# Hybrid block: differential attention, state-space mixing and gated FFN, 256 tokens

A Trainium2 kernel in Tile, and a series of changes to it. Each change is traced through the code, then its result is given.

The kernel runs a list of `Block` objects in sequence, each multiplying a two-half token matrix by a weight matrix streamed in 128-row chunks through `raw` tiles and, once `late["ffn"]` is set, partly through `b8` tiles. Each weight chunk is split into float32r `hi` and `lo` parts, and the activations are split in the same way, so that several `T` matmuls per chunk accumulate in the four `acc` banks, to which `dn_alloc` adds the `side` and `side2` banks. While the blocks run, `pump` issues pieces of the preparation, state-space, attention and transpose tasks, which use the `side` and `side2` banks. Data dependencies and slot releases order the engines; where `pin[0]` is True, the wrappers `V`, `A` and `T` also keep each engine in program order. `state["cap"]` limits how far ahead the weight splits run at the end of `glu`, and around the end of `wo1` and the start of `ffn0`, where the transposed `zT` is produced.

## The inputs

The reference program's inputs, by name, type and shape:

~~~text
x: float32 [1, 256, 2048]
w_in: float32 [1, 2048, 8192]
lambda_q1: float32 [1, 64]
lambda_k1: float32 [1, 64]
lambda_q2: float32 [1, 64]
lambda_k2: float32 [1, 64]
subln_w: float32 [1, 128]
ssm_a_re: float32 [1, 64, 64]
ssm_a_im: float32 [1, 64, 64]
ssm_log_dt: float32 [1, 64]
ssm_b_re: float32 [1, 64, 64, 16]
ssm_b_im: float32 [1, 64, 64, 16]
ssm_c_re: float32 [1, 64, 16, 64]
ssm_c_im: float32 [1, 64, 16, 64]
ssm_d: float32 [1, 64, 16]
w_glu: float32 [1, 1024, 1024]
b_glu: float32 [1, 1024]
w_attn_branch: float32 [1, 1024, 2048]
w_ssm_branch: float32 [1, 1024, 2048]
w_out: float32 [1, 2048, 2048]
norm_mix_pre: float32 [1, 2048]
norm_mix_post: float32 [1, 2048]
w_ffn_gate: float32 [1, 2048, 5632]
w_ffn_up: float32 [1, 2048, 5632]
w_ffn_down: float32 [1, 5632, 2048]
norm_ffn_pre: float32 [1, 2048]
norm_ffn_post: float32 [1, 2048]
~~~

## The kernel

This version passes the check below. Parts that the changes do not touch are left out, as marked.

~~~python
import math
from contextlib import ExitStack
import concourse.bass as bass
import concourse.tile as tile
from concourse import mybir
from concourse.masks import make_identity
from concourse._compat import with_exitstack
F32 = mybir.dt.float32
F32R = mybir.dt.float32r
BF16 = mybir.dt.bfloat16
I32 = mybir.dt.int32
AF = mybir.ActivationFunctionType
ALU = mybir.AluOpType
AX = mybir.AxisListType
PSUM = bass.MemoryType.PSUM
P = 128
S = 256
DM = 2048
AW = 1024
DFF = 5632
NH = 8
NG = 8
EPS = 1e-6
LAM_INIT = 0.8 - 0.6 * math.exp(0.0)
BG, PL = 1.45, False
WARM = 26
WARM2 = 11
PIN = 1
GY = 0.1
DEBUG = {}
class InOrder:
    def __init__(self, tc, engine, pin):
        self.tc, self.engine, self.pin = tc, engine, pin
    def __getattr__(self, name):
        f = getattr(self.engine, name)
        def call(*a, **kw):
            ins = f(*a, **kw)
            return self.tc.keep_in_program_order(ins) if self.pin[0] else ins
        return call
class Block:
    def __init__(self, name, nk, load, lhs, evac, order=None, pre=None, post=None,
                 budget=0.0, pool_lo=False, alloc=None, mm=None, ensure=None, before=None):
        self.name, self.nk, self.load, self.lhs, self.evac = name, nk, load, lhs, evac
        self.order, self.pre, self.post, self.budget = order, pre, post, budget
        self.pool_lo, self.alloc, self.mm, self.ensure = pool_lo, alloc, mm, ensure
        self.before = before or {}
def bank_order(nk, head=1, tail=2):
    steps = []
    banks = [(t, c) for t in range(2) for c in range(2)]
    if head:
        steps.append([(k, t, c) for t, c in banks for k in range(head)])
    for k in range(head, nk - tail):
        steps.append([(k, t, c) for t, c in banks])
    if tail:
        steps.append([(k, t, c) for t, c in banks for k in range(nk - tail, nk)])
    return steps
def token_order(nk, head=0, tail=0):
    steps = []
    if head:
        for t in range(2):
            for k in range(head):
                steps.append([(k, t, c) for c in range(2)])
    else:
        steps.append([(0, t, c) for t in range(2) for c in range(2)])
        head = 1
    for k in range(head, nk - tail):
        steps.append([(k, t, c) for t in range(2) for c in range(2)])
    for t in range(2):
        if tail:
            for c in range(2):
                steps.append([(k, t, c) for k in range(nk - tail, nk)])
    return steps
@with_exitstack
def hybrid_block_kernel(
# ... lines 75 to 80 left out
):
    nc = tc.nc
    pin = [True]
    V, A, T = (InOrder(tc, e, pin) for e in (nc.vector, nc.scalar, nc.tensor))
    G = nc.gpsimd
    def dbg(name, ap):
        if name in DEBUG:
            d = DEBUG[name]
            nc.sync.dma_start(d, ap.bitcast(F32) if ap.dtype == F32R else ap)
# ... lines 90 to 92 left out
    const = ctx.enter_context(tc.tile_pool(name="const", bufs=1))
    tpool = ctx.enter_context(tc.tile_pool(name="tpool", bufs=2))
    b8 = ctx.enter_context(tc.tile_pool(name="b8", bufs=6))
    acc_pool = ctx.enter_context(tc.tile_pool(name="acc", bufs=4, space=PSUM))
    side_pool = ctx.enter_context(tc.tile_pool(name="side", bufs=2, space=PSUM))
    ring = ctx.enter_context(tc.tile_pool(name="ring", bufs=1))
    gap = ctx.enter_context(tc.tile_pool(name="gap", bufs=1))
    phase = ctx.enter_context(ExitStack())
    mixp = phase.enter_context(tc.tile_pool(name="mixp", bufs=1))
    late = {}
    uid = [0]
    def nm(s):
        uid[0] += 1
        return f"{s}_{uid[0]}"
    def side():
        return side_pool.tile([P, 512], F32, tag="side", name=nm("side"))
    def side2():
        return side_pool.tile([P, 2, 512], F32, tag="side2", name=nm("side2"), bufs=1)
    cyc = dict(n=0, t=None)
    def side4():
        cyc["n"] += 1
        if cyc["n"] % 4 == 3:
            cyc["t"] = side2()
        return side() if cyc["n"] % 4 in (1, 2) else cyc["t"][:, 1 if cyc["n"] % 4 == 0 else 0, :]
    def big8(dtype=F32, shape=(P, 2048)):
        return b8.tile(list(shape), dtype, tag="b8", name=nm("b8"))
    def small(shape, tag, dtype=F32, bufs=1, pool=None):
        return (pool or mixp).tile(list(shape), dtype, tag=tag, name=nm(tag), bufs=bufs)
    class Scratch:
        def __init__(self, pieces):
            self.t = pieces
            self.at = [0] * len(pieces)
            self.tags = {}
        def tile(self, shape, dtype=F32, tag=None, name=None, bufs=1):
            n = 1
            for d in shape[1:]:
                n *= d
            key = (tag, n)
            if tag is None or key not in self.tags:
                i = next(i for i, a in enumerate(self.at) if a + n <= self.t[i].shape[1])
                self.tags[key] = (i, self.at[i])
                self.at[i] += n
            i, a = self.tags[key]
            v = self.t[i][:shape[0], a:a + n]
            if len(shape) == 3:
                v = v.rearrange("p (a b) -> p a b", a=shape[1])
            return v
    ga = gap.tile([P, 2, 2, 1024], F32, name="ga")
    flat = []
    state = dict(loaded=0, split=0, cap=None)
    raws, his, los = {}, {}, {}
    def do_load(i):
        blk, k = flat[i]
        if late.get("ffn") and i % 8 in (4, 6):
            r = big8(shape=(P, 2, 1024))
            blk.load(k, r)
            raws[i], raws[i + 1] = r[:, 0, :], r[:, 1, :]
            return 2
        r = ring.tile([P, 1, 1024], F32, tag="raw", name=nm("raw"), bufs=4)
        blk.load(k, r)
        raws[i] = r[:, 0, :]
        return 1
    def do_split(i):
        blk, k = flat[i]
        if late and i % 5 >= 3:
            h = late["pool"].tile([P, 1024], F32R, tag="hi", name=nm("hi"), bufs=2)
            l = late["pool"].tile([P, 1024], F32R, tag="lo", name=nm("lo"), bufs=2)
        else:
            h = ring.tile([P, 1024], F32R, tag="hi", name=nm("hi"), bufs=3)
            l = ring.tile([P, 1024], F32R, tag="lo", name=nm("lo"), bufs=3)
        if i == 0:
            first_split(h, l, raws.pop(0))
            his[i], los[i] = h, l
            return
        if blk.ensure:
            blk.ensure(k)
        A.copy(h, raws[i])
        (G if blk.pool_lo and k % 4 == 3 else V).tensor_tensor(l, raws[i], h.bitcast(F32), op=ALU.subtract)
        his[i], los[i] = h, l
        del raws[i]
    def ensure(i):
        ahead = min(i + (4 if late else 2 if i else 1), len(flat) - 1)
        hi_i = ahead if state["cap"] is None else min(ahead, state["cap"])
        while state["loaded"] <= min(ahead + (8 if late.get("ffn") else 4), len(flat) - 1):
            state["loaded"] += do_load(state["loaded"])
        while state["split"] <= hi_i:
            do_split(state["split"])
            state["split"] += 1
    def cap(blk, n, start=False):
        state["cap"] = None if n is None else blk.base + n
        if start:
            pin[0] = True
    def unpin():
        pin[0] = False
    tasks = []
    def pump(budget):
        was, pin[0] = pin[0], False
        while budget > 0 and tasks:
            try:
                r = next(tasks[0][1])
                if r == "switch":
                    tasks.append(tasks.pop(0))
                else:
                    budget -= r
            except StopIteration:
                tasks.pop(0)
        pin[0] = was
        return budget
    carry = [0.0]
    def drain(name):
        while any(n == name for n, _ in tasks):
            try:
                if next(tasks[0][1]) == "switch":
                    tasks.append(tasks.pop(0))
            except StopIteration:
                tasks.pop(0)
    def run_block(blk, base):
        if blk.pre:
            blk.pre()
        accs = blk.alloc() if blk.alloc else {
            (t, c): acc_pool.tile([P, 512], F32, tag="acc", name=nm("acc"))
            for t in range(2) for c in range(2)}
        left = {}
        for st in blk.order:
            for k, t, c in st:
                left[(k, t, c)] = 1
        seen = {}
        total = {}
        for st in blk.order:
            for m in st:
                key = blk.akey(m) if hasattr(blk, "akey") else (m[1], m[2])
                total[key] = total.get(key, 0) + 1
        queued = []
        for n_st, st in enumerate(blk.order):
            if n_st in blk.before:
                blk.before[n_st]()
            ensure(base + max(m[0] for m in st))
            for m in st:
                k, t, c = m
# ... lines 232 to 261 left out
        if blk.post:
            blk.post()
    def load_std(w, col):
        def f(k, r):
            nc.sync.dma_start(
                r, w[k * P:(k + r.shape[1]) * P, col:col + 1024].rearrange("(a p) c -> p a c", p=P))
        return f
    ident = const.tile([P, P], F32, name="ident")
    make_identity(nc, ident)
    identb = const.tile([P, P], BF16, name="identb")
    maskb = const.tile([P, P], BF16, name="maskb")
    half = const.tile([P, 4], F32, name="half")
    G.memset(half, -0.5)
    def transpose(dst, src, rows=P):
        T.transpose(dst, src, ident[:rows, :rows])
    xT_h = tpool.tile([P, 16, S], F32R, tag="T16", name="xT_h")
    xT_l = tpool.tile([P, 16, S], F32R, tag="T16", name="xT_l")
    xn = [big8(), big8()]
    wrow = const.tile([16, P], F32, name="wrow")
    A.dma_start(wrow, norm_mix_pre[0].rearrange("(a p) -> a p", p=P))
    prow = const.tile([96, P], F32, name="prow")
    r0 = 0
    rows = []
    for ap, n in ((norm_ffn_pre[0].rearrange("(a p) -> a p", p=P), 16),
# ... lines 286 to 290 left out
        r0 += n
    def load_x(cb):
        for t in range(2):
            nc.sync.dma_start(xn[t][:, cb * 512:cb * 512 + 512],
                              x[t * P:(t + 1) * P, cb * 512:cb * 512 + 512])
    def load_x0(cc):
        for t in range(2):
            nc.sync.dma_start(xn[t][:, cc:cc + 256], x[t * P:(t + 1) * P, cc:cc + 256])
# ... lines 299 to 301 left out
    def warm_up(n):
        for _ in range(n):
            T.matmul(wps[:, :P], warm, warm, start=True, stop=True)
    wps = side()
    warm_up(WARM)
    wmix = const.tile([P, 16], F32, name="wmix")
# ... lines 308 to 310 left out
    par = const.tile([P, 96], F32, name="par")
    wffn, bglu, dT, are, aim = (par[:, a:b] for a, b in ((0, 16), (16, 24), (24, 32), (32, 64), (64, 96)))
    ssx = const.tile([P, 2, 4], F32, name="ssx")
    def x_transposes(kk):
        ps = side4()
        for j in range(2):
            for t in range(2):
                k = 2 * kk + j
                transpose(ps[:, j * S + t * P:j * S + t * P + P], xn[t][:, k * P:(k + 1) * P])
        return ps
    def x_hi(k, ps):
        c = k % 2 * S
        A.activation(xT_h[:, k, :], ps[:, c:c + S], AF.Identity, scale=wmix[:, k:k + 1])
    def x_lo(k, ps):
        c = k % 2 * S
        V.scalar_tensor_tensor(xT_l[:, k, :], ps[:, c:c + S], wmix[:, k:k + 1],
                               xT_h[:, k, :].bitcast(F32), op0=ALU.mult, op1=ALU.subtract)
    def x_piece(kk):
        ps = x_transposes(kk)
        for k in (2 * kk, 2 * kk + 1):
            x_hi(k, ps)
            x_lo(k, ps)
    def make_rstd(ss, n, tag, inv):
        ms = const.tile([P, n], F32, name=nm(tag + "m"))
        V.tensor_scalar(ms, ss, inv, EPS, op0=ALU.mult, op1=ALU.add)
        r = const.tile([P, n], F32, name=nm(tag))
        G.tensor_tensor(r, ms, half[:, :n], op=ALU.pow)
        return r
    hold = {}
    def x_norm(i):
        if 0 <= i < 8:
            t, cb = i % 2, i // 2
            tc.keep_in_program_order(A.activation(
                small([P, 512], "prob", bufs=3), xn[t][:, cb * 512:cb * 512 + 512], AF.Square,
                accum_out=ssx[:, t, cb:cb + 1]))
        if i == 7:
            tot = const.tile([P, 2], F32, name="ssxt")
            V.tensor_reduce(tot, ssx, axis=AX.X, op=ALU.add)
            hold["rstd"] = make_rstd(tot, 2, "rstdx", 1.0 / DM)
    def dve_exp(dst, src, n, pool):
        M = 12582912.0 + 127.0
        t = {k: pool.tile([P, n], F32, tag=f"ex{k}", name=nm("ex")) for k in "xkrp"}
# ... lines 353 to 362 left out
    def dve_sincos(s_out, c_out, th, n, pool):
        M = 12582912.0
        t = {k: pool.tile([P, n], F32, tag=f"sc{k}", name=nm("sc")) for k in "qnzsca"}
# ... lines 366 to 370 left out
        def trunc(v, bits):
            f = struct.unpack("<I", struct.pack("<f", v))[0]
            f &= ~((1 << (24 - bits)) - 1)
            return struct.unpack("<f", struct.pack("<I", f))[0]
# ... lines 375 to 407 left out
    def prep():
# ... lines 409 to 419 left out
        cn = [mixp.tile([P, NG, 64], F32, name=nm("cn")) for _ in range(2)]
        for t_, ap in zip(cn, (ssm_c_re, ssm_c_im)):
            G.dma_start(t_, ap[0].rearrange("(a g) h p -> (g h) a p", g=8))
        ldt = pp.tile([32, 2], F32, name="ldt")
        G.dma_start(ldt, ssm_log_dt[0].rearrange("(a g) -> a g", g=2))
        lamv = pp.tile([P, 4, 64], F32, name="lamv")
        for j, ap in enumerate((lambda_q1, lambda_k1, lambda_q2, lambda_k2)):
            G.dma_start(lamv[:, j, :], ap.partition_broadcast(P) if False else ap.broadcast_to([P, 64]))
        subw = const.tile([P, P], F32, name="subw")
# ... lines 429 to 433 left out
        ldx = pp.tile([32, 2, 64], F32, name="ldx")
# ... lines 435 to 437 left out
        e_in = pp.tile([P, 34], F32, name="e_in")
        V.tensor_copy(e_in[:, 0:32], ps[:, :32])
        lm = pp.tile([P, 2, 64], F32, name="lm")
        V.tensor_tensor(lm, lamv[:, 0:4:2, :], lamv[:, 1:4:2, :], op=ALU.mult)
        V.tensor_reduce(e_in[:, 32:34], lm, axis=AX.X, op=ALU.add)
        e1 = pp.tile([P, 34], F32, name="e1")
        dve_exp(e1, e_in, 34, pp)
        yield 2.0
        nlam = const.tile([P, 1], F32, name="nlam")
# ... lines 447 to 452 left out
        adt = pp.tile([P, 32], F32, name="adt")
        V.tensor_tensor(adt, are, dt, op=ALU.mult)
        rr = mixp.tile([P, 32], F32, name="rr")
# ... lines 456 to 458 left out
        th = pp.tile([P, 8, 32], F32, name="th")
# ... lines 460 to 463 left out
        sn = pp.tile([P, 8, 32], F32, name="sn")
        cs = pp.tile([P, 8, 32], F32, name="cs")
        fl = lambda t_: t_.rearrange("p a b -> p (a b)")
        yield from dve_sincos(fl(sn), fl(cs), fl(th), 256, pp)
        w = [pp.tile([P, 32], F32, name=nm("cw")) for _ in range(6)]
# ... lines 469 to 493 left out
        bb = [mixp.tile([P, 32, 16], F32, name=nm("bb")) for _ in range(2)]
        bc = lambda c_: c_.unsqueeze(1).broadcast_to([P, 16, 32])
        tmp = [pp.tile([P, 16, 32], F32, name=nm("bt")) for _ in range(2)]
# ... lines 497 to 502 left out
        for base in (0, 4):
            c_ = mixp.tile([P, 32, 16], F32, name=nm("tabc"))
            s_ = mixp.tile([P, 32, 16], F32, name=nm("tabs"))
            G.memset(c_[:, :, 0:1], 1.0)
            G.memset(s_[:, :, 0:1], 0.0)
            t1 = pp.tile([P, 32, 8], F32, tag="tt1", name=nm("tt1"))
            t2 = pp.tile([P, 32, 8], F32, tag="tt2", name=nm("tt2"))
# ... lines 510 to 524 left out
        for i in range(2):
            blkB.append([mixp.tile([P, 4, 32], F32, name=nm("blkB")) for _ in range(2)])
            blkC.append([mixp.tile([P, 4, 32], F32, name=nm("blkC")) for _ in range(2)])
# ... lines 528 to 547 left out
    def ssm():
# ... lines 549 to 561 left out
        def finish(g, bC, sre, sim):
            yp = side()
            for o, st in enumerate((sre, sim)):
                for j in range(4):
                    T.matmul(yp[32 * j:32 * j + 32, :S], bC[o][:, j, :], st[:, j, :],
                             start=(o == 0), stop=(o == 1), skip_group_check=True)
            V.scalar_tensor_tensor(uT[:, g, :], uT[:, g, :], dT[:, g:g + 1], yp[:, :S],
                                   op0=ALU.mult, op1=ALU.add)
# ... lines 570 to 599 left out
        def bu_mm(hf):
            uh, ul, bh, bl, _ = hold["grp"]
            bu = side2()
            for o in range(2):
                for bx, ux, n in ((bh, uh, 0), (bl, uh, 1), (bh, ul, 2)):
                    for jj in range(2):
                        j = 2 * hf + jj
                        rsl = slice(32 * j, 32 * j + 32)
                        T.matmul(bu[:, jj, o * S:(o + 1) * S], bx[rsl, o, :], ux[rsl, :],
                                 start=(o == 0 and n == 0), stop=(n == 2), skip_group_check=True)
            return bu
# ... lines 611 to 614 left out
        for hh in range(2 * NG):
# ... lines 616 to 622 left out
            if hf == 1 and g + 1 < NG:
                yield from group(g + 1)
            tA, tB, tC, tD = (small([P, 2, S], "ss" + n) for n in "ABCD")
            prr, pii = bu[:, :, 0:S], bu[:, :, S:2 * S]
            V.tensor_tensor(tA, prr, tcs, op=ALU.mult)
# ... lines 628 to 632 left out
            V.tensor_tensor(tD, prr, tss, op=ALU.mult)
            V.tensor_tensor(tC, tC, tD, op=ALU.subtract)
            yield 1.2
            if pend:
# ... lines 637 to 643 left out
            for jj in range(2):
                rb = hold["rr"][:, 2 * hh + jj:2 * hh + jj + 1].broadcast_to([P, S])
                V.tensor_tensor_scan(tB[:, jj, :], rb, tA[:, jj, :], 0.0, op0=ALU.mult, op1=ALU.add)
                V.tensor_tensor_scan(tD[:, jj, :], rb, tC[:, jj, :], 0.0, op0=ALU.mult, op1=ALU.add)
                yield 0.7
            if sre is None:
                sre = small([P, 4, S], "sre")
                sim = small([P, 4, S], "sim")
            V.tensor_tensor(tA, tB, tcs, op=ALU.mult)
            V.tensor_tensor(tC, tD, tss, op=ALU.mult)
            G.tensor_tensor(sre[:, 2 * hf:2 * hf + 2, :], tA, tC, op=ALU.subtract)
            yield 1.2
            V.tensor_tensor(tB, tB, tss, op=ALU.mult)
# ... lines 657 to 661 left out
        yield 2.5
        finish(*pend)
        y1h, y1l = big8(F32R, (P, 8, S)), big8(F32R, (P, 8, S))
        hold["y1"] = (y1h, y1l)
        yield 0.4
        for k in range(8):
            tc.keep_in_program_order(A.activation(uT[:, k, :], uT[:, k, :], AF.Gelu_apprx_tanh))
            yield GY
        tc.keep_in_program_order(A.activation(const.tile([P, 1], F32, name="presig"), half[:, :1], AF.Sigmoid))
        for k in range(8):
            tc.keep_in_program_order(A.copy(y1h[:, k, :], uT[:, k, :]))
            V.tensor_tensor(y1l[:, k, :], uT[:, k, :], y1h[:, k, :].bitcast(F32), op=ALU.subtract)
            yield 0.4
        dbg("yT", uT)
    def attn():
        q, k, v = hold["q"], hold["k"], hold["v"]
        yh = big8(F32R, (P, 8, S))
# ... lines 679 to 681 left out
        def s_qk(h):
            ps = side()
            for i, src in enumerate((q, k)):
                for t in range(2):
                    transpose(ps[:, i * S + t * P:i * S + t * P + P],
                              src[:, t * 1024 + h * P:t * 1024 + (h + 1) * P])
            qk = small([P, 2, S], "qk")
            A.copy(qk.rearrange("p a b -> p (a b)"), ps)
            live["qk", h] = qk
            yield 0.1
        off = (0, 256)
        def s_soft(h):
            qk = live.pop(("qk", h))
            ps = side2()
            sc = [ps[:, :, 0:P], ps[:, :, P:3 * P]]
            for t in range(2):
                n = (t + 1) * P
                for c in range(2):
                    cr = slice(64 * c, 64 * c + 64)
                    T.matmul(sc[t][:, c, :], qk[cr, 0, t * P:(t + 1) * P], qk[cr, 1, 0:n],
                             start=(t == 0), stop=False, skip_group_check=True)
            for t in range(2):
                for c in range(2):
                    T.matmul(sc[t][:, c, t * P:t * P + P], identb, maskb,
                             start=False, stop=(t == 1), skip_group_check=True)
            mx = small([P, 2, 2], "mx", bufs=2)
            for t in range(2):
                V.tensor_reduce(mx[:, t, :], sc[t], axis=AX.X, op=ALU.max)
            nmx = small([P, 2, 2], "nmx", bufs=2)
            V.tensor_scalar(nmx, mx, -0.125, None, op0=ALU.mult)
            yield 1.0
            sm = small([P, 2, 2], "sm", bufs=2)
            p_ = small([P, 768], "prob", bufs=3)
            for t in range(2):
                n = (t + 1) * P
# ... lines 717 to 723 left out
        def s_a(h):
            p_, sm = live["p", h], live.pop(("sm", h))
            rs = small([P, 2, 2], "rs", bufs=2)
            V.reciprocal(rs, sm)
            V.tensor_tensor(rs[:, :, 1], rs[:, :, 1], hold["nlam"].broadcast_to([P, 2]), op=ALU.mult)
            for t in range(2):
                n = (t + 1) * P
                p0, p1 = (p_[:, off[t] + c * n:off[t] + (c + 1) * n] for c in range(2))
                V.tensor_scalar(p1, p1, rs[:, t, 1:2], None, op0=ALU.mult)
                V.scalar_tensor_tensor(p0, p0, rs[:, t, 0:1], p1, op0=ALU.mult, op1=ALU.add)
            yield 0.9
        def s_at(h):
            p_ = live.pop(("p", h))
            ps = side()
            for i, (t, kt) in enumerate(((0, 0), (1, 0), (1, 1))):
                transpose(ps[:, i * P:(i + 1) * P], p_[:, off[t] + kt * P:off[t] + (kt + 1) * P])
            aT = small([P, 384], "aT", bufs=2)
            A.copy(aT, ps[:, :384])
            live["aT", h] = aT
            yield 0.1
# ... lines 744 to 761 left out
        def s_o(h):
            o, ro = live["o", h]
            for t in range(2):
                V.scalar_tensor_tensor(o[:, t, :], o[:, t, :], ro[:, t:t + 1], hold["subw"],
                                       op0=ALU.mult, op1=ALU.mult)
            yield 0.4
        def s_out(h):
            o, _ = live.pop(("o", h))
            ps = side()
            for t in range(2):
                transpose(ps[:, t * P:(t + 1) * P], o[:, t, :])
            A.copy(yh[:, h, :], ps[:, :S])
            V.tensor_tensor(yl[:, h, :], ps[:, :S], yh[:, h, :].bitcast(F32), op=ALU.subtract)
            yield 0.4
# ... lines 776 to 780 left out
    def lhs_of(th, tl):
        def f(k, t):
            return th[:, k, t * P:(t + 1) * P], tl[:, k, t * P:(t + 1) * P]
        return f
    eng = [0]
    def scaled_copy(dst, src, sc):
        eng[0] += 1
        if eng[0] % 4:
            A.activation(dst, src, AF.Copy, scale=sc)
        else:
            V.tensor_scalar(dst, src, sc, None, op0=ALU.mult)
    def proj_evac(name):
        def f(key, accs):
            t, c = key
            if name not in hold:
                hold[name] = big8()
            scaled_copy(hold[name][:, t * 1024 + c * 512:t * 1024 + c * 512 + 512], accs[key],
                        hold["rstd"][:, t:t + 1])
        return f
    lx = lhs_of(xT_h, xT_l)
    blocks = []
    def add(*a, **kw):
        b = Block(*a, **kw)
        if b.order is None:
            b.order = bank_order(b.nk)
        blocks.append(b)
        return b
    def first_split(h, l, raw):
        ps = x_transposes(0)
        warm_up(WARM2)
        lo, hi = slice(0, 512), slice(512, 1024)
        V.tensor_copy(h[:, lo], raw[:, lo])
        x_hi(0, ps)
        A.copy(h[:, hi], raw[:, hi])
        for cs in (lo, hi):
            V.tensor_tensor(l[:, cs], raw[:, cs], h[:, cs].bitcast(F32), op=ALU.subtract)
        x_lo(0, ps)
        x_hi(1, ps)
        x_lo(1, ps)
    xdone = [1]
    def x_ensure(k):
        while xdone[0] <= min(k // 2, 7):
            x_piece(xdone[0])
            xdone[0] += 1
        x_norm(k - 8)
    def first_load(k, r):
        if k == 0:
            for c in (0, 512):
                nc.sync.dma_start(r[:, 0, c:c + 512], w_in[0:P, 3072 + c:3584 + c])
            load_x0(256)
            return
        load_std(w_in, 3072)(k, r)
        if k in (1, 3, 6):
            load_x((1, 3, 6).index(k) + 1)
    tasks.append(("prep", prep()))
    add("ssm", 16, first_load, lx, proj_evac("u"), budget=1.2, ensure=x_ensure)
    def post_u():
        dbg("u", hold["u"])
        tasks.append(("s5", ssm()))
# ... lines 840 to 843 left out
    def post_v():
        tasks.append(("attn", attn()))
        hold["switch"] = True
    blocks[-1].post = post_v
    def ga_evac(half_):
        def f(key, accs):
            t, c = key
            scaled_copy(ga[:, t, half_, c * 512:c * 512 + 512], accs[key], hold["rstd"][:, t:t + 1])
        return f
    for hf in range(2):
        add(f"ga{hf}", 16, load_std(w_in, 4096 + 1024 * hf), lx, ga_evac(hf), budget=BG, pool_lo=PL)
    def wa_pre():
        drain("attn")
        for t in range(2):
            for hf in range(2):
                A.activation(ga[:, t, hf, :], ga[:, t, hf, :], AF.Sigmoid)
        dbg("ya_h", hold["ya"][0]); dbg("ya_l", hold["ya"][1])
    def lya(k, t):
        yh, yl = hold["ya"]
        return yh[:, k, t * P:(t + 1) * P], yl[:, k, t * P:(t + 1) * P]
    def wa_evac(hf):
        def f(key, accs):
            t, c = key
            d = ga[:, t, hf, c * 512:c * 512 + 512]
            V.tensor_tensor(d, accs[key], d, op=ALU.mult)
        return f
    for hf in range(2):
        add(f"wa{hf}", 8, load_std(w_wa, 1024 * hf), lya, wa_evac(hf), budget=BG, pool_lo=PL,
            pre=wa_pre if hf == 0 else None)
    def gs_evac(half_):
        def f(key, accs):
            t, c = key
            if ("gs", half_) not in hold:
                hold[("gs", half_)] = big8()
            A.activation(hold[("gs", half_)][:, t * 1024 + c * 512:t * 1024 + c * 512 + 512], accs[key],
                         AF.Sigmoid, scale=hold["rstd"][:, t:t + 1])
        return f
    for hf in range(2):
        add(f"gs{hf}", 16, load_std(w_in, 6144 + 1024 * hf), lx, gs_evac(hf), budget=BG, pool_lo=PL)
    def glu_pre():
        drain("s5")
        phase.close()
        late["pool"] = phase.enter_context(tc.tile_pool(name="late", bufs=1))
        hold["hT"] = late["pool"].tile([P, 44, S], F32, name="hT")
        hold["y2"] = (big8(F32R, (P, 8, S)), big8(F32R, (P, 8, S)))
    def glu_alloc():
        return [acc_pool.tile([P, 512], F32, tag="acc", name=nm("acc")) for _ in range(4)]
    def glu_mm(m, accs, h, l, first, last):
        k, mt, _ = m
        y1h, y1l = hold["y1"]
        ps = accs[mt // 2][:, (mt % 2) * S:(mt % 2) * S + S]
        ws = slice(mt * P, (mt + 1) * P)
        T.matmul(ps, h[:, ws], y1h[:, k, :], start=(first and mt % 2 == 0), stop=False, skip_group_check=True)
        T.matmul(ps, h[:, ws], y1l[:, k, :], start=False, stop=False, skip_group_check=True)
        T.matmul(ps, l[:, ws], y1h[:, k, :], start=False, stop=last, skip_group_check=True)
    def glu_evac(key, accs):
        mt = key[0]
        if mt % 2 == 0:
            return
        ks = slice(mt - 1, mt + 1)
        sg = hold["hT"][:, ks, :]
        for m in (0, 1):
            A.activation(sg[:, m, :], accs[mt // 2][:, m * S:m * S + S], AF.Sigmoid,
                         bias=bglu[:, mt - 1 + m:mt + m])
        V.tensor_tensor(sg, sg, hold["yT"][:, ks, :], op=ALU.mult)
        y2h, y2l = hold["y2"]
        A.copy(y2h[:, ks, :], sg)
        V.tensor_tensor(y2l[:, ks, :], sg, y2h[:, ks, :].bitcast(F32), op=ALU.subtract)
    add("glu", 8, load_std(w_glu, 0), None, glu_evac, mm=glu_mm, alloc=glu_alloc, pre=glu_pre,
        order=[[(k, mt, 0) for mt in range(8)] for k in range(6)]
        + [[(k, mt, 0) for mt in (2 * b, 2 * b + 1) for k in (6, 7)] for b in range(4)], budget=0.6,
        before={6: lambda: cap(glu, 10, True)})
    glu = blocks[-1]
    def ly2(k, t):
        yh, yl = hold["y2"]
        return yh[:, k, t * P:(t + 1) * P], yl[:, k, t * P:(t + 1) * P]
    def ws_evac(hf):
        def f(key, accs):
            t, c = key
            g = hold[("gs", hf)][:, t * 1024 + c * 512:t * 1024 + c * 512 + 512]
            d = ga[:, t, hf, c * 512:c * 512 + 512]
            V.tensor_tensor(g, accs[key], g, op=ALU.mult)
            V.tensor_tensor(d, d, g, op=ALU.add)
        return f
    mT = {}
    def m_transpose(hf):
        if not mT:
            mT["h"] = tpool.tile([P, 16, S], F32R, tag="T16", name="mT_h")
            mT["l"] = tpool.tile([P, 16, S], F32R, tag="T16", name="mT_l")
        for kk in range(4):
            ps = side4()
            for j in range(2):
                for t in range(2):
                    cc = (2 * kk + j) * P
                    transpose(ps[:, j * S + t * P:j * S + t * P + P], ga[:, t, hf, cc:cc + P])
            k0 = hf * 8 + 2 * kk
            A.copy(mT["h"][:, k0:k0 + 2, :].rearrange("p a b -> p (a b)"), ps)
            V.tensor_tensor(mT["l"][:, k0:k0 + 2, :].rearrange("p a b -> p (a b)"), ps,
                            mT["h"][:, k0:k0 + 2, :].rearrange("p a b -> p (a b)").bitcast(F32),
                            op=ALU.subtract)
            yield 0.6
    def ws_post(hf):
        def f():
            tasks.append((f"mt{hf}", m_transpose(hf)))
        return f
    for hf in range(2):
        add(f"ws{hf}", 8, load_std(w_ws, 1024 * hf), ly2, ws_evac(hf), budget=0.8, post=ws_post(hf),
            before={0: lambda: cap(glu, None), 1: unpin} if hf == 0 else None)
    def lm(k, t):
        return mT["h"][:, k, t * P:(t + 1) * P], mT["l"][:, k, t * P:(t + 1) * P]
    ssm_ = const.tile([P, 2, 4], F32, name="ssm_")
    ssh = const.tile([P, 2, 4], F32, name="ssh")
    hx = []
    wpost = []
    def wo_pre():
        drain("mt0")
        drain("mt1")
        w_ = big8()
        A.dma_start(w_, norm_mix_post.broadcast_to([P, DM]))
        wpost.append(w_)
        for t in range(2):
            h_ = big8()
            A.dma_start(h_, x[t * P:(t + 1) * P, :])
            hx.append(h_)
        hold["mix"] = [big8(), big8()]
    def wo_square(key, accs, hf):
        t, c = key
        A.activation(ga[:, 0, 0, 0:512], accs[key], AF.Square, accum_out=ssm_[:, t, 2 * hf + c:2 * hf + c + 1])
    def wo_scale(key, accs, hf):
        t, c = key
        cs = slice(hf * 1024 + c * 512, hf * 1024 + c * 512 + 512)
        V.tensor_tensor(hold["mix"][t][:, cs], accs[key], wpost[0][:, cs], op=ALU.mult)
    def wo_evac(hf):
        def f(key, accs):
            if hf == 1 and key == (1, 1):
                def rest():
                    wo_scale((1, 0), accs, 1)
                    wo_square(key, accs, 1)
                    norm_h(1)
                h_split(0, 0, rest)
                wo_scale(key, accs, 1)
                h_add(1, 0)
                return
            wo_square(key, accs, hf)
            if hf == 1 and key[1] == 1:
                norm_h(0)
            if (hf, key) != (1, (1, 0)):
                wo_scale(key, accs, hf)
            if hf == 1 and key[1] == 1:
                h_add(0, 0)
        return f
    zT = {}
    zs = {}
    rm = {}
    def norm_h(t):
        tot = const.tile([P, 1], F32, name=nm("mtot"))
        V.tensor_reduce(tot, ssm_[:, t, :], axis=AX.X, op=ALU.add)
        rm[t] = make_rstd(tot, 1, "rstdm", 1.0 / DM)
        if not zT:
            zT["h"] = tpool.tile([P, 16, S], F32R, tag="T16", name="zT_h")
            zT["l"] = tpool.tile([P, 16, S], F32R, tag="T16", name="zT_l")
    def h_add(t, cb):
        cs = slice(cb * 512, cb * 512 + 512)
        V.scalar_tensor_tensor(hx[t][:, cs], hold["mix"][t][:, cs], rm[t], hx[t][:, cs],
                               op0=ALU.mult, op1=ALU.add)
    def h_transpose(t, cb):
        ps = side4()
        for j in range(4):
            k = 4 * cb + j
            transpose(ps[:, j * P:(j + 1) * P], hx[t][:, k * P:(k + 1) * P])
        z = ga[:, 1, (t + 2 * cb) % 4 // 2, (t + 2 * cb) % 2 * 512:(t + 2 * cb) % 2 * 512 + 512].rearrange(
            "p (a b) -> p a b", a=4)
        V.tensor_tensor(z, ps.rearrange("p (a b) -> p a b", a=4),
                        wffn[:, 4 * cb:4 * cb + 4].unsqueeze(2).broadcast_to([P, 4, P]), op=ALU.mult)
        zs[t, cb] = z
    def h_split(t, cb, between=None):
        z = zs[t, cb]
        hi, lo = (zT[n][:, 4 * cb:4 * cb + 4, t * P:(t + 1) * P] for n in "hl")
        def split(a, b):
            A.copy(hi[:, a:b, :], z[:, a:b, :])
            V.tensor_tensor(lo[:, a:b, :], z[:, a:b, :], hi[:, a:b, :].bitcast(F32), op=ALU.subtract)
        if cb == 0:
            split(0, 1)
            if between:
                between()
            split(1, 4)
        else:
            split(0, 4)
    def h_piece(t, cb):
        h_transpose(t, cb)
        h_split(t, cb)
    def wo_post():
        hold["sc"] = big8()
    def h_square(t, cb):
        tc.keep_in_program_order(A.activation(
            hold["sc"][:, 1536:2048], hx[t][:, cb * 512:cb * 512 + 512], AF.Square,
            accum_out=ssh[:, t, cb:cb + 1]))
    def norm2():
        tot = const.tile([P, 2], F32, name="ssht")
        V.tensor_reduce(tot, ssh, axis=AX.X, op=ALU.add)
        hold["rstd2"] = make_rstd(tot, 2, "rstdh", 1.0 / DM)
        late["ffn"] = True
    add("wo0", 16, load_std(w_out, 0), lm, wo_evac(0), budget=0.6, pre=wo_pre)
    add("wo1", 16, load_std(w_out, 1024), lm, wo_evac(1), budget=0.6,
        order=token_order(16, tail=3)[:-2] + [[(13, 1, 0), (13, 1, 1)], [(14, 1, 0), (15, 1, 0)],
                                              [(14, 1, 1), (15, 1, 1)]],
        before={12: lambda: cap(wo1, 17, True), 13: lambda: cap(wo1, 17, True), 16: lambda: cap(wo1, 18), 17: lambda: h_transpose(0, 0)},
        post=wo_post)
    wo1 = blocks[-1]
    def lz(k, t):
        return zT["h"][:, k, t * P:(t + 1) * P], zT["l"][:, k, t * P:(t + 1) * P]
    def load_ffn(b):
        def f(k, r):
            for w, c0 in ((w_g, 0), (w_u, 512)):
                nc.sync.dma_start(r[:, :, c0:c0 + 512],
                                  w[k * P:(k + r.shape[1]) * P, b * 512:(b + 1) * 512].rearrange("(a p) c -> p a c", p=P))
        return f
    hid = {}
    wpost2 = []
    def ffn_evac(b):
        def f(key, accs):
            t, c = key
            if c == 0:
                return
            sg = hold["sc"][:, t * 512:t * 512 + 512]
            A.activation(sg, accs[(t, 0)], AF.Silu, scale=hold["rstd2"][:, t:t + 1])
            V.scalar_tensor_tensor(sg, accs[(t, 1)], hold["rstd2"][:, t:t + 1], sg,
                                   op0=ALU.mult, op1=ALU.mult)
            hid[(b, t)] = sg
            if t == 1:
                tasks.append((f"hid{b}", hid_t(b)))
        return f
    def hid_t(b):
        for t in range(2):
            ps = side4()
            sg = hid.pop((b, t))
            for j in range(4):
                transpose(ps[:, j * P:(j + 1) * P], sg[:, j * P:(j + 1) * P])
            A.copy(hold["hT"][:, 4 * b:4 * b + 4, t * P:(t + 1) * P], ps.rearrange("p (j q) -> p j q", j=4))
            yield 0.5
    NB = DFF // 512
    for b in range(NB):
        pre = None
        if b == 1:
            def pre():
                w_ = big8()
                A.dma_start(w_, norm_ffn_post.broadcast_to([P, DM]))
                wpost2.append(w_)
        add(f"ffn{b}", 16, load_ffn(b), lz, ffn_evac(b), budget=0.6, pre=pre,
            )
    blocks[-NB].order = token_order(16, head=4)[:8] + bank_order(16)[4:]
    def steps(*fs):
        def f():
            for g, *a in fs:
                g(*a)
        return f
    blocks[-NB].before = {
        0: steps((cap, wo1, 19)), 3: steps((h_piece, 1, 0)),
        4: steps((cap, wo1, 20), (h_add, 0, 1)),
        5: steps((cap, wo1, 21), (h_add, 1, 1), (h_piece, 0, 1)),
        6: steps((cap, wo1, 22), (h_add, 0, 2)),
        7: steps((cap, wo1, 23), (h_piece, 1, 1), (h_add, 1, 2)),
        8: steps((cap, wo1, None), (h_add, 0, 3)),
        9: steps((unpin,), (h_add, 1, 3), (h_piece, 0, 2), (h_square, 0, 0)),
        10: steps((h_piece, 1, 2), (h_square, 1, 0)),
        11: steps((h_square, 0, 1), ),
        12: steps((h_piece, 0, 3), (h_square, 1, 1)),
        13: steps((h_piece, 1, 3), (h_square, 0, 2)),
        14: steps((h_square, 1, 2), (h_square, 0, 3)),
        15: steps((h_square, 1, 3), (norm2,))}
    hs = {}
    def down_ensure(ci):
        if ci % 2:
            return
        k = ci // 2
        hh = small([P, S], "hTh", F32R, bufs=3, pool=late["pool"])
        hl = small([P, S], "hTl", F32R, bufs=3, pool=late["pool"])
        A.copy(hh, hold["hT"][:, k, :])
        V.tensor_tensor(hl, hold["hT"][:, k, :], hh.bitcast(F32), op=ALU.subtract)
        hs[k] = (hh, hl)
    def ldn(ci, t):
        hh, hl = hs[ci // 2]
        return hh[:, t * P:(t + 1) * P], hl[:, t * P:(t + 1) * P]
    def load_dn(ci, r):
        k, c0, n = ci // 2, ci % 2 * 1024, r.shape[1]
        nc.sync.dma_start(r.rearrange("p a c -> p (a c)"), w_d[k * P:(k + 1) * P, c0:c0 + 1024 * n])
    def dn_alloc():
        d = {}
        wide = side2()
        for t in range(2):
            for c in range(4):
                if c < 2:
                    d[(t, c)] = acc_pool.tile([P, 512], F32, tag="acc", name=nm("acc"))
                else:
                    d[(t, c)] = side() if t == 1 else wide[:, c - 2, :]
        return d
    ssf = const.tile([P, 2, 4], F32, name="ssf")
    def dn_evac(key, accs):
        t, c = key
        if key == (0, 0):
            hold["f"] = [tpool.tile([P, DM], F32, tag="T16", name=nm("f")) for _ in range(2)]
            pin[0] = True
        if key == (0, 2):
            return
        cs = (2, 3) if key == (0, 3) else (c,)
        for c_ in cs:
            A.activation(hold["sc"][:, 1536:2048], accs[(t, c_)], AF.Square, accum_out=ssf[:, t, c_:c_ + 1])
        if c == 3:
            tot = const.tile([P, 1], F32, name=nm("ftot"))
            V.tensor_reduce(tot, ssf[:, t, :], axis=AX.X, op=ALU.add)
            hold["rf", t] = make_rstd(tot, 1, "rstdf", 1.0 / DM)
        for c_ in cs:
            sl = slice(c_ * 512, c_ * 512 + 512)
            V.tensor_tensor(hold["f"][t][:, sl], accs[(t, c_)], wpost2[0][:, sl], op=ALU.mult)
# ... lines 1158 to 1166 left out
    def dn_finish(t, c0, n, eng=None):
        f, r, cs = hold["f"][t], hold["rf", t], slice(c0, c0 + n)
        if eng:
            A.activation(f[:, cs], f[:, cs], AF.Copy, scale=r)
            eng.tensor_tensor(hx[t][:, cs], f[:, cs], hx[t][:, cs], op=ALU.add)
        else:
            V.scalar_tensor_tensor(hx[t][:, cs], f[:, cs], r, hx[t][:, cs], op0=ALU.mult, op1=ALU.add)
        nc.sync.dma_start(out[t * P:(t + 1) * P, cs], hx[t][:, cs])
# ... lines 1175 to 1182 left out
    def dn_pre():
        for b in range(NB):
            drain(f"hid{b}")
# ... lines 1186 to 1193 left out
_INS = ['x', 'w_in', 'lambda_q1', 'lambda_k1', 'lambda_q2', 'lambda_k2', 'subln_w',
# ... lines 1195 to 1197 left out
_OUTS = [((1, 256, 2048), 'float32')]
def kernel(**inputs):
# ... lines 1200 to 1206 left out
    for name in _INS:
        a = _np.ascontiguousarray(inputs[name])
        arrays[f"in_{name}_dram"] = a
        args.append(nc.dram_tensor(f"in_{name}_dram", a.shape, _mybir.dt.from_np(a.dtype), kind="ExternalInput").ap())
    for i, (shape, dtype) in enumerate(_OUTS):
        dt = _mybir.dt.from_np(_np.dtype(dtype))
        args.append(nc.dram_tensor(f"out_{i}_dram", shape, dt, kind="ExternalOutput").ap())
# ... lines 1214 to 1219 left out
~~~

## The check

Each version is built for the chip and then run in the instruction-level simulator with its race detector on. The run must end, and the outputs must be finite and agree with the reference within bounds. A version can fail by a data race (a PSUM bank conflict among them), a semaphore race, a deadlock, NaN or inf, wrong values, a read of memory that it has not written, or a refusal by the build. The simulator fills memory that was never written with NaN and refuses most reads of bytes that still belong to an earlier tile. Tile gives a tile its slot at its first write; tiles of one tag take their slots in the order in which the code first writes them, while other ready work may be reordered; a deadlock over slots is found when the kernel is built.

## Change 1, to the kernel above

~~~diff
--- before.py
+++ after.py
@@ -22,11 +22,10 @@
 NG = 8
 EPS = 1e-6
 LAM_INIT = 0.8 - 0.6 * math.exp(0.0)
-BG, PL = 1.45, False
+BG, PL = 1.35, False
 WARM = 26
 WARM2 = 11
 PIN = 1
-GY = 0.1
 DEBUG = {}
 class InOrder:
     def __init__(self, tc, engine, pin):
@@ -178,12 +177,6 @@
         while state["split"] <= hi_i:
             do_split(state["split"])
             state["split"] += 1
-    def cap(blk, n, start=False):
-        state["cap"] = None if n is None else blk.base + n
-        if start:
-            pin[0] = True
-    def unpin():
-        pin[0] = False
     tasks = []
     def pump(budget):
         was, pin[0] = pin[0], False
@@ -665,11 +658,10 @@
         hold["y1"] = (y1h, y1l)
         yield 0.4
         for k in range(8):
-            tc.keep_in_program_order(A.activation(uT[:, k, :], uT[:, k, :], AF.Gelu_apprx_tanh))
-            yield GY
-        tc.keep_in_program_order(A.activation(const.tile([P, 1], F32, name="presig"), half[:, :1], AF.Sigmoid))
+            A.activation(uT[:, k, :], uT[:, k, :], AF.Gelu_apprx_tanh)
+            yield 0.1
         for k in range(8):
-            tc.keep_in_program_order(A.copy(y1h[:, k, :], uT[:, k, :]))
+            A.copy(y1h[:, k, :], uT[:, k, :])
             V.tensor_tensor(y1l[:, k, :], uT[:, k, :], y1h[:, k, :].bitcast(F32), op=ALU.subtract)
             yield 0.4
         dbg("yT", uT)
@@ -884,7 +876,6 @@
         drain("s5")
         phase.close()
         late["pool"] = phase.enter_context(tc.tile_pool(name="late", bufs=1))
-        hold["hT"] = late["pool"].tile([P, 44, S], F32, name="hT")
         hold["y2"] = (big8(F32R, (P, 8, S)), big8(F32R, (P, 8, S)))
     def glu_alloc():
         return [acc_pool.tile([P, 512], F32, tag="acc", name=nm("acc")) for _ in range(4)]
@@ -900,20 +891,17 @@
         mt = key[0]
         if mt % 2 == 0:
             return
-        ks = slice(mt - 1, mt + 1)
-        sg = hold["hT"][:, ks, :]
-        for m in (0, 1):
-            A.activation(sg[:, m, :], accs[mt // 2][:, m * S:m * S + S], AF.Sigmoid,
-                         bias=bglu[:, mt - 1 + m:mt + m])
-        V.tensor_tensor(sg, sg, hold["yT"][:, ks, :], op=ALU.mult)
-        y2h, y2l = hold["y2"]
-        A.copy(y2h[:, ks, :], sg)
-        V.tensor_tensor(y2l[:, ks, :], sg, y2h[:, ks, :].bitcast(F32), op=ALU.subtract)
+        for m in (mt - 1, mt):
+            ps = accs[m // 2][:, (m % 2) * S:(m % 2) * S + S]
+            sg = small([P, S], "glus", bufs=2, pool=late["pool"])
+            A.activation(sg, ps, AF.Sigmoid, bias=bglu[:, m:m + 1])
+            V.tensor_tensor(sg, sg, hold["yT"][:, m, :], op=ALU.mult)
+            y2h, y2l = hold["y2"]
+            A.copy(y2h[:, m, :], sg)
+            V.tensor_tensor(y2l[:, m, :], sg, y2h[:, m, :].bitcast(F32), op=ALU.subtract)
     add("glu", 8, load_std(w_glu, 0), None, glu_evac, mm=glu_mm, alloc=glu_alloc, pre=glu_pre,
         order=[[(k, mt, 0) for mt in range(8)] for k in range(6)]
-        + [[(k, mt, 0) for mt in (2 * b, 2 * b + 1) for k in (6, 7)] for b in range(4)], budget=0.6,
-        before={6: lambda: cap(glu, 10, True)})
-    glu = blocks[-1]
+        + [[(k, mt, 0) for mt in (2 * b, 2 * b + 1) for k in (6, 7)] for b in range(4)], budget=0.6)
     def ly2(k, t):
         yh, yl = hold["y2"]
         return yh[:, k, t * P:(t + 1) * P], yl[:, k, t * P:(t + 1) * P]
@@ -947,8 +935,7 @@
             tasks.append((f"mt{hf}", m_transpose(hf)))
         return f
     for hf in range(2):
-        add(f"ws{hf}", 8, load_std(w_ws, 1024 * hf), ly2, ws_evac(hf), budget=0.8, post=ws_post(hf),
-            before={0: lambda: cap(glu, None), 1: unpin} if hf == 0 else None)
+        add(f"ws{hf}", 8, load_std(w_ws, 1024 * hf), ly2, ws_evac(hf), budget=0.8, post=ws_post(hf))
     def lm(k, t):
         return mT["h"][:, k, t * P:(t + 1) * P], mT["l"][:, k, t * P:(t + 1) * P]
     ssm_ = const.tile([P, 2, 4], F32, name="ssm_")
@@ -1038,6 +1025,8 @@
         tc.keep_in_program_order(A.activation(
             hold["sc"][:, 1536:2048], hx[t][:, cb * 512:cb * 512 + 512], AF.Square,
             accum_out=ssh[:, t, cb:cb + 1]))
+    def unpin():
+        pin[0] = False
     def norm2():
         tot = const.tile([P, 2], F32, name="ssht")
         V.tensor_reduce(tot, ssh, axis=AX.X, op=ALU.add)
@@ -1047,9 +1036,13 @@
     add("wo1", 16, load_std(w_out, 1024), lm, wo_evac(1), budget=0.6,
         order=token_order(16, tail=3)[:-2] + [[(13, 1, 0), (13, 1, 1)], [(14, 1, 0), (15, 1, 0)],
                                               [(14, 1, 1), (15, 1, 1)]],
-        before={12: lambda: cap(wo1, 17, True), 13: lambda: cap(wo1, 17, True), 16: lambda: cap(wo1, 18), 17: lambda: h_transpose(0, 0)},
+        before={12: lambda: cap(1, True), 13: lambda: cap(1, True), 16: lambda: cap(2), 17: lambda: h_transpose(0, 0)},
         post=wo_post)
     wo1 = blocks[-1]
+    def cap(n, start=False):
+        state["cap"] = None if n is None else wo1.base + 16 + n
+        if start:
+            pin[0] = True
     def lz(k, t):
         return zT["h"][:, k, t * P:(t + 1) * P], zT["l"][:, k, t * P:(t + 1) * P]
     def load_ffn(b):
@@ -1065,6 +1058,8 @@
             t, c = key
             if c == 0:
                 return
+            if "hT" not in hold:
+                hold["hT"] = late["pool"].tile([P, 44, S], F32, name="hT")
             sg = hold["sc"][:, t * 512:t * 512 + 512]
             A.activation(sg, accs[(t, 0)], AF.Silu, scale=hold["rstd2"][:, t:t + 1])
             V.scalar_tensor_tensor(sg, accs[(t, 1)], hold["rstd2"][:, t:t + 1], sg,
@@ -1098,12 +1093,12 @@
                 g(*a)
         return f
     blocks[-NB].before = {
-        0: steps((cap, wo1, 19)), 3: steps((h_piece, 1, 0)),
-        4: steps((cap, wo1, 20), (h_add, 0, 1)),
-        5: steps((cap, wo1, 21), (h_add, 1, 1), (h_piece, 0, 1)),
-        6: steps((cap, wo1, 22), (h_add, 0, 2)),
-        7: steps((cap, wo1, 23), (h_piece, 1, 1), (h_add, 1, 2)),
-        8: steps((cap, wo1, None), (h_add, 0, 3)),
+        0: steps((cap, 3)), 3: steps((h_piece, 1, 0)),
+        4: steps((cap, 4), (h_add, 0, 1)),
+        5: steps((cap, 5), (h_add, 1, 1), (h_piece, 0, 1)),
+        6: steps((cap, 6), (h_add, 0, 2)),
+        7: steps((cap, 7), (h_piece, 1, 1), (h_add, 1, 2)),
+        8: steps((cap, None), (h_add, 0, 3)),
         9: steps((unpin,), (h_add, 1, 3), (h_piece, 0, 2), (h_square, 0, 0)),
         10: steps((h_piece, 1, 2), (h_square, 1, 0)),
         11: steps((h_square, 0, 1), ),
~~~

It drops the in-order gelu and copies, the early sigmoid and the `glu` split cap, gives `glu_evac` its own `glus` tiles, allocates `hT` at the first FFN evacuation, and lowers `BG`. Two things are to be checked: whether `hT` fits in `late` beside `glus` and the split tiles, and whether the `hi`/`lo` tiles split ahead during `glu` get slots without a circular wait.

In `late`, `hT` takes 44 × 256 × 4 bytes, 44 KB per partition. `glus` adds 2 × 1 KB, `hi` and `lo` 2 × 4 KB each, `hTh` and `hTl` 3 × 1 KB each: 68 KB. The page "SBUF — State Buffer" of the Trainium skill gives about 208 KB usable. `tpool` takes 32, `b8` 48, `ring` 40 and `ga` 16, and `phase.close()` has ended `mixp`. That leaves about 4 KB for `const`, whose printed tiles come to about 3.2 KB. `hT` already lay in `late` before the change, so only the 2 KB of `glus` is new, and `hT` fits.

In `glu`, `ensure` splits four indices ahead, and five consecutive indices use three `ring` pairs and two `late` pairs. Step 6 asks for index 7 and so splits 10 and 11. Pair 10 reuses pair 5, last read in step 5. Pair 11 reuses pair 6, which is read until step 9, behind that split.

Steps 6 to 9 need only pairs 6 and 7, split by step 3, `y1h` and `y1l`, finished by `drain("s5")`, and banks opened in step 0. None of them needs the split of 11 or `glu_evac`, so `T` runs on and frees the slot.

Verdict: it passes the check.

Result: the version passed the check.

## Change 2, on top of change 1

~~~diff
--- before.py
+++ after.py
@@ -1022,15 +1022,13 @@
     def wo_post():
         hold["sc"] = big8()
     def h_square(t, cb):
-        tc.keep_in_program_order(A.activation(
-            hold["sc"][:, 1536:2048], hx[t][:, cb * 512:cb * 512 + 512], AF.Square,
-            accum_out=ssh[:, t, cb:cb + 1]))
-    def unpin():
-        pin[0] = False
+        A.activation(hold["sc"][:, 1536:2048], hx[t][:, cb * 512:cb * 512 + 512], AF.Square,
+                     accum_out=ssh[:, t, cb:cb + 1])
     def norm2():
         tot = const.tile([P, 2], F32, name="ssht")
         V.tensor_reduce(tot, ssh, axis=AX.X, op=ALU.add)
         hold["rstd2"] = make_rstd(tot, 2, "rstdh", 1.0 / DM)
+        pin[0] = False
         late["ffn"] = True
     add("wo0", 16, load_std(w_out, 0), lm, wo_evac(0), budget=0.6, pre=wo_pre)
     add("wo1", 16, load_std(w_out, 1024), lm, wo_evac(1), budget=0.6,
@@ -1096,12 +1094,12 @@
         0: steps((cap, 3)), 3: steps((h_piece, 1, 0)),
         4: steps((cap, 4), (h_add, 0, 1)),
         5: steps((cap, 5), (h_add, 1, 1), (h_piece, 0, 1)),
-        6: steps((cap, 6), (h_add, 0, 2)),
-        7: steps((cap, 7), (h_piece, 1, 1), (h_add, 1, 2)),
-        8: steps((cap, None), (h_add, 0, 3)),
-        9: steps((unpin,), (h_add, 1, 3), (h_piece, 0, 2), (h_square, 0, 0)),
-        10: steps((h_piece, 1, 2), (h_square, 1, 0)),
-        11: steps((h_square, 0, 1), ),
+        6: steps((cap, 6), (h_piece, 1, 1), (h_add, 0, 2)),
+        7: steps((cap, 7), (h_add, 1, 2)),
+        8: steps((cap, None)),
+        9: steps((h_piece, 0, 2), (h_square, 0, 0)),
+        10: steps((h_piece, 1, 2), (h_add, 0, 3), (h_square, 1, 0)),
+        11: steps((h_add, 1, 3), (h_square, 0, 1)),
         12: steps((h_piece, 0, 3), (h_square, 1, 1)),
         13: steps((h_piece, 1, 3), (h_square, 0, 2)),
         14: steps((h_square, 1, 2), (h_square, 0, 3)),
~~~

It keeps `pin` set until `norm2`, drops the explicit ordering in `h_square`, and moves several `h_add` and `h_piece` calls among the steps of `ffn0`. Two things are to be checked: whether no instruction pinned up to `norm2` needs a slot freed only by one behind it, and whether each `h_add(t, cb)` precedes the `h_piece` and `h_square` that read those columns.

`pin[0]` becomes True at step 12 of `wo1` and now stays so until `norm2`, before step 15 of `ffn0`. `h_square` goes through `A`, so it is still pinned. It first writes `sc` before step 9: `wpost`, two `hx`, two `mix` and `sc` are six tiles for six `b8` slots, and FFN loads enter `b8` only after `norm2`. From step 8 to step 17, step s multiplies chunk s − 4 and splits chunk s, whose slots chunk s − 5 left one step earlier. `zT` is first written in the evacuation of key `(1, 1)`, behind every `wo1` matmul that reads `mT`. A `side4` bank returns four pieces later, after `V` has read it into `z`. Each of these waits points at work ahead of it.

`wo_evac` issues `h_add` for column block 0. For halves 0 and 1, the adds stand at steps 4 and 5 for block 1, 6 and 7 for block 2, 10 and 11 for block 3. The pieces follow at 5 and 6, 9 and 10, 12 and 13; the squares at 11 and 12, 13 and 14, 14 and 15. Within step 5, `h_add(1, 1)` is for the piece at step 6.

Verdict: it passes the check.

Result: the version passed the check.

## Change 3, on top of change 2

~~~diff
--- before.py
+++ after.py
@@ -953,34 +953,19 @@
             A.dma_start(h_, x[t * P:(t + 1) * P, :])
             hx.append(h_)
         hold["mix"] = [big8(), big8()]
-    def wo_square(key, accs, hf):
-        t, c = key
-        A.activation(ga[:, 0, 0, 0:512], accs[key], AF.Square, accum_out=ssm_[:, t, 2 * hf + c:2 * hf + c + 1])
-    def wo_scale(key, accs, hf):
-        t, c = key
-        cs = slice(hf * 1024 + c * 512, hf * 1024 + c * 512 + 512)
-        V.tensor_tensor(hold["mix"][t][:, cs], accs[key], wpost[0][:, cs], op=ALU.mult)
     def wo_evac(hf):
         def f(key, accs):
-            if hf == 1 and key == (1, 1):
-                def rest():
-                    wo_scale((1, 0), accs, 1)
-                    wo_square(key, accs, 1)
-                    norm_h(1)
-                h_split(0, 0, rest)
-                wo_scale(key, accs, 1)
-                h_add(1, 0)
-                return
-            wo_square(key, accs, hf)
-            if hf == 1 and key[1] == 1:
-                norm_h(0)
-            if (hf, key) != (1, (1, 0)):
-                wo_scale(key, accs, hf)
-            if hf == 1 and key[1] == 1:
-                h_add(0, 0)
+            t, c = key
+            cc = hf * 1024 + c * 512
+            junk = ga[:, 0, 0, 0:512]
+            A.activation(junk, accs[key], AF.Square, accum_out=ssm_[:, t, 2 * hf + c:2 * hf + c + 1])
+            if hf == 1 and c == 1:
+                norm_h(t)
+            V.tensor_tensor(hold["mix"][t][:, cc:cc + 512], accs[key], wpost[0][:, cc:cc + 512], op=ALU.mult)
+            if hf == 1 and c == 1:
+                h_add(t, 0)
         return f
     zT = {}
-    zs = {}
     rm = {}
     def norm_h(t):
         tot = const.tile([P, 1], F32, name=nm("mtot"))
@@ -998,28 +983,14 @@
         for j in range(4):
             k = 4 * cb + j
             transpose(ps[:, j * P:(j + 1) * P], hx[t][:, k * P:(k + 1) * P])
-        z = ga[:, 1, (t + 2 * cb) % 4 // 2, (t + 2 * cb) % 2 * 512:(t + 2 * cb) % 2 * 512 + 512].rearrange(
-            "p (a b) -> p a b", a=4)
-        V.tensor_tensor(z, ps.rearrange("p (a b) -> p a b", a=4),
-                        wffn[:, 4 * cb:4 * cb + 4].unsqueeze(2).broadcast_to([P, 4, P]), op=ALU.mult)
-        zs[t, cb] = z
-    def h_split(t, cb, between=None):
-        z = zs[t, cb]
-        hi, lo = (zT[n][:, 4 * cb:4 * cb + 4, t * P:(t + 1) * P] for n in "hl")
-        def split(a, b):
-            A.copy(hi[:, a:b, :], z[:, a:b, :])
-            V.tensor_tensor(lo[:, a:b, :], z[:, a:b, :], hi[:, a:b, :].bitcast(F32), op=ALU.subtract)
-        if cb == 0:
-            split(0, 1)
-            if between:
-                between()
-            split(1, 4)
-        else:
-            split(0, 4)
-    def h_piece(t, cb):
-        h_transpose(t, cb)
-        h_split(t, cb)
+        for j in range(4):
+            k = 4 * cb + j
+            d = slice(t * P, (t + 1) * P)
+            A.activation(zT["h"][:, k, d], ps[:, j * P:(j + 1) * P], AF.Identity, scale=wffn[:, k:k + 1])
+            V.scalar_tensor_tensor(zT["l"][:, k, d], ps[:, j * P:(j + 1) * P], wffn[:, k:k + 1],
+                                   zT["h"][:, k, d].bitcast(F32), op0=ALU.mult, op1=ALU.subtract)
     def wo_post():
+        late["ffn"] = True
         hold["sc"] = big8()
     def h_square(t, cb):
         A.activation(hold["sc"][:, 1536:2048], hx[t][:, cb * 512:cb * 512 + 512], AF.Square,
@@ -1029,7 +1000,6 @@
         V.tensor_reduce(tot, ssh, axis=AX.X, op=ALU.add)
         hold["rstd2"] = make_rstd(tot, 2, "rstdh", 1.0 / DM)
         pin[0] = False
-        late["ffn"] = True
     add("wo0", 16, load_std(w_out, 0), lm, wo_evac(0), budget=0.6, pre=wo_pre)
     add("wo1", 16, load_std(w_out, 1024), lm, wo_evac(1), budget=0.6,
         order=token_order(16, tail=3)[:-2] + [[(13, 1, 0), (13, 1, 1)], [(14, 1, 0), (15, 1, 0)],
@@ -1091,19 +1061,14 @@
                 g(*a)
         return f
     blocks[-NB].before = {
-        0: steps((cap, 3)), 3: steps((h_piece, 1, 0)),
-        4: steps((cap, 4), (h_add, 0, 1)),
-        5: steps((cap, 5), (h_add, 1, 1), (h_piece, 0, 1)),
-        6: steps((cap, 6), (h_piece, 1, 1), (h_add, 0, 2)),
-        7: steps((cap, 7), (h_add, 1, 2)),
-        8: steps((cap, None)),
-        9: steps((h_piece, 0, 2), (h_square, 0, 0)),
-        10: steps((h_piece, 1, 2), (h_add, 0, 3), (h_square, 1, 0)),
-        11: steps((h_add, 1, 3), (h_square, 0, 1)),
-        12: steps((h_piece, 0, 3), (h_square, 1, 1)),
-        13: steps((h_piece, 1, 3), (h_square, 0, 2)),
-        14: steps((h_square, 1, 2), (h_square, 0, 3)),
-        15: steps((h_square, 1, 3), (norm2,))}
+        0: steps((cap, 3)), 2: steps((h_transpose, 1, 0)),
+        4: steps((cap, None), (h_add, 0, 1), (h_transpose, 0, 1)),
+        6: steps((h_add, 1, 1), (h_transpose, 1, 1), (h_square, 0, 0), (h_square, 1, 0)),
+        8: steps((h_add, 0, 2), (h_transpose, 0, 2), (h_square, 0, 1)),
+        10: steps((h_add, 1, 2), (h_transpose, 1, 2), (h_square, 1, 1)),
+        12: steps((h_add, 0, 3), (h_transpose, 0, 3), (h_square, 0, 2)),
+        14: steps((h_add, 1, 3), (h_transpose, 1, 3), (h_square, 1, 2)),
+        16: steps((h_square, 0, 3), (h_square, 1, 3), (norm2,))}
     hs = {}
     def down_ensure(ci):
         if ci % 2:
~~~

It simplifies `wo_evac`, makes `h_transpose` write `zT` straight from PSUM, spreads the `ffn0` work over even steps, and sets `late["ffn"]` in `wo_post`. Two things are to be checked: whether `b8` has a slot for `sc` at its first `h_square` while `hx`, `mix` and FFN loads hold theirs, and whether `zT`'s first write gets a `T16` slot while `wo1` still reads `mT`.

When `wo1` ends, the six `b8` slots belong to `wpost`, two `hx` and two `mix`, with one free, and loads have reached `ffn0` chunk 7. With `late["ffn"]` set in `wo_post`, `ensure` loads to ahead + 8 and sends `i % 8 in (4, 6)` to `big8`. Step 0 puts chunks 12/13 in the free slot; step 2 puts 14/15 in the slot `wpost` gives up. `sc` is first written by `h_square(0, 0)`, before step 6, with all six held.

The engines have been in order since `wo1` step 12. The stalled square blocks the `A.copy` that splits chunk 6, and `V`'s subtract needs that copy. `V` therefore never reaches `h_add(0, 3)` at step 12 or `h_add(1, 3)` at step 14, which would release `mix`. `hx` lives on, and chunks 12 to 15 are split further behind on `A`. Chunks 6 to 9 keep the four `raw` slots, so the load of chunk 10 waits too. The circle is closed.

At `T16`, `zT` waits only for step 17 of `wo1`, whose operands are ready, so `T` releases `mT`. The deadlock is in `b8`.

Verdict: it deadlocks.

Result: the version deadlocked.

~~~text
DeadlockException: Deadlock detected!
Tile raw_1132_6011 (needed by I-6012, InstDMACopy from kernel.py::1019) is waiting for a slot of tag 'raw' of pool 'ring' (bufs=4); all of that tag's slots are held by raw_1112_5913, raw_1113_5916, raw_1130_6005, raw_1131_6008.
Tile b8_1125_6000 (needed by I-6111, InstActivation from kernel.py::36) is waiting for a slot of tag 'b8' of pool 'b8' (bufs=6); all of that tag's slots are held by b8_1012_5361, b8_1013_5363, b8_1014_5365, b8_1015_5366, b8_1134_6017, b8_1138_6049.
If the tiles on a line above must be live at the same time, raise bufs= for their tag or give some of them another tag.
  line 1172, in kernel: with _tile.TileContext(nc, schedule_with_timeline_sim=True) as tc:
~~~

## Change 4, on top of change 2

~~~diff
--- before.py
+++ after.py
@@ -953,34 +953,19 @@
             A.dma_start(h_, x[t * P:(t + 1) * P, :])
             hx.append(h_)
         hold["mix"] = [big8(), big8()]
-    def wo_square(key, accs, hf):
-        t, c = key
-        A.activation(ga[:, 0, 0, 0:512], accs[key], AF.Square, accum_out=ssm_[:, t, 2 * hf + c:2 * hf + c + 1])
-    def wo_scale(key, accs, hf):
-        t, c = key
-        cs = slice(hf * 1024 + c * 512, hf * 1024 + c * 512 + 512)
-        V.tensor_tensor(hold["mix"][t][:, cs], accs[key], wpost[0][:, cs], op=ALU.mult)
     def wo_evac(hf):
         def f(key, accs):
-            if hf == 1 and key == (1, 1):
-                def rest():
-                    wo_scale((1, 0), accs, 1)
-                    wo_square(key, accs, 1)
-                    norm_h(1)
-                h_split(0, 0, rest)
-                wo_scale(key, accs, 1)
-                h_add(1, 0)
-                return
-            wo_square(key, accs, hf)
-            if hf == 1 and key[1] == 1:
-                norm_h(0)
-            if (hf, key) != (1, (1, 0)):
-                wo_scale(key, accs, hf)
-            if hf == 1 and key[1] == 1:
-                h_add(0, 0)
+            t, c = key
+            cc = hf * 1024 + c * 512
+            junk = ga[:, 0, 0, 0:512]
+            A.activation(junk, accs[key], AF.Square, accum_out=ssm_[:, t, 2 * hf + c:2 * hf + c + 1])
+            if hf == 1 and c == 1:
+                norm_h(t)
+            V.tensor_tensor(hold["mix"][t][:, cc:cc + 512], accs[key], wpost[0][:, cc:cc + 512], op=ALU.mult)
+            if hf == 1 and c == 1:
+                h_add(t, 0)
         return f
     zT = {}
-    zs = {}
     rm = {}
     def norm_h(t):
         tot = const.tile([P, 1], F32, name=nm("mtot"))
@@ -998,27 +983,12 @@
         for j in range(4):
             k = 4 * cb + j
             transpose(ps[:, j * P:(j + 1) * P], hx[t][:, k * P:(k + 1) * P])
-        z = ga[:, 1, (t + 2 * cb) % 4 // 2, (t + 2 * cb) % 2 * 512:(t + 2 * cb) % 2 * 512 + 512].rearrange(
-            "p (a b) -> p a b", a=4)
-        V.tensor_tensor(z, ps.rearrange("p (a b) -> p a b", a=4),
-                        wffn[:, 4 * cb:4 * cb + 4].unsqueeze(2).broadcast_to([P, 4, P]), op=ALU.mult)
-        zs[t, cb] = z
-    def h_split(t, cb, between=None):
-        z = zs[t, cb]
-        hi, lo = (zT[n][:, 4 * cb:4 * cb + 4, t * P:(t + 1) * P] for n in "hl")
-        def split(a, b):
-            A.copy(hi[:, a:b, :], z[:, a:b, :])
-            V.tensor_tensor(lo[:, a:b, :], z[:, a:b, :], hi[:, a:b, :].bitcast(F32), op=ALU.subtract)
-        if cb == 0:
-            split(0, 1)
-            if between:
-                between()
-            split(1, 4)
-        else:
-            split(0, 4)
-    def h_piece(t, cb):
-        h_transpose(t, cb)
-        h_split(t, cb)
+        for j in range(4):
+            k = 4 * cb + j
+            d = slice(t * P, (t + 1) * P)
+            A.activation(zT["h"][:, k, d], ps[:, j * P:(j + 1) * P], AF.Identity, scale=wffn[:, k:k + 1])
+            V.scalar_tensor_tensor(zT["l"][:, k, d], ps[:, j * P:(j + 1) * P], wffn[:, k:k + 1],
+                                   zT["h"][:, k, d].bitcast(F32), op0=ALU.mult, op1=ALU.subtract)
     def wo_post():
         hold["sc"] = big8()
     def h_square(t, cb):
@@ -1091,17 +1061,17 @@
                 g(*a)
         return f
     blocks[-NB].before = {
-        0: steps((cap, 3)), 3: steps((h_piece, 1, 0)),
+        0: steps((cap, 3)), 2: steps((h_transpose, 1, 0)),
         4: steps((cap, 4), (h_add, 0, 1)),
-        5: steps((cap, 5), (h_add, 1, 1), (h_piece, 0, 1)),
-        6: steps((cap, 6), (h_piece, 1, 1), (h_add, 0, 2)),
-        7: steps((cap, 7), (h_add, 1, 2)),
+        5: steps((cap, 5), (h_transpose, 0, 1), (h_add, 1, 1)),
+        6: steps((cap, 6)),
+        7: steps((cap, 7), (h_transpose, 1, 1), (h_add, 0, 2)),
         8: steps((cap, None)),
-        9: steps((h_piece, 0, 2), (h_square, 0, 0)),
-        10: steps((h_piece, 1, 2), (h_add, 0, 3), (h_square, 1, 0)),
-        11: steps((h_add, 1, 3), (h_square, 0, 1)),
-        12: steps((h_piece, 0, 3), (h_square, 1, 1)),
-        13: steps((h_piece, 1, 3), (h_square, 0, 2)),
+        9: steps((h_transpose, 0, 2), (h_add, 1, 2), (h_square, 0, 0)),
+        10: steps((h_transpose, 1, 2), (h_add, 0, 3), (h_square, 1, 0)),
+        11: steps((h_square, 0, 1), (h_square, 1, 1)),
+        12: steps((h_transpose, 0, 3), (h_add, 1, 3)),
+        13: steps((h_transpose, 1, 3), (h_square, 0, 2)),
         14: steps((h_square, 1, 2), (h_square, 0, 3)),
         15: steps((h_square, 1, 3), (norm2,))}
     hs = {}
~~~

It simplifies `wo_evac`, replaces `h_split` and the staging `z` with per-chunk writes of `zT` from PSUM, and reschedules the `ffn0` steps. Two things are to be checked: whether `zT`'s first write in `h_transpose(0, 0)` can wait for `mT`'s release without blocking the matmuls that release it, and whether each `side4` bank is free of its earlier readers before new transposes fill it.

The first `A.activation` into `zT["h"]` needs a `T16` slot, and `mT_h` and `mT_l` hold both until step 17 of `wo1`. The four transposes of `h_transpose(0, 0)` stand ahead of step 17 on `T` and need only `hx[0]`, `ident` and a `side4` bank. After them `T` goes straight to chunks 14 and 15 of key `(1, 1)`. These read pairs split by step 11 and accumulate in a bank opened at step 0, so nothing held behind the stalled `A` or `V` is required. Step 17 completes, `mT` is released, and the eight writes of `zT` proceed. The next `side4` request, `h_transpose(1, 0)`, comes at step 2 of `ffn0`, behind step 17.

`side` has two slots and `side2` one tile of two banks, 512 fp32 each. `side4` takes two `side` tiles, then both halves of `side2`, so a bank returns after four calls. Each call issues its four `A` reads and four `V` reads of `ps` itself, so the transposes that reuse the bank wait only for reads three or more calls back, ahead on in-order engines. Two engines on one bank are kept apart by bank-level dependencies.

Verdict: it passes the check.

Result: the version passed the check.
